# A change to a kernel

A Trainium2 kernel in raw Bass. Each change is traced through the code before it is run; then its result is given, and at the end why.

## The inputs

From the reference program:

~~~python
D_MODEL = 1024
BATCH = 1
SEQ = 256
DEPTH = 2
CHUNK = 64
Q_BLOCK = 128
N_A_LAYERS = DEPTH // 2
N_B_LAYERS = DEPTH - N_A_LAYERS
EPS = 1e-6
NEG = -1e30
A_HEADS = 16
A_HEAD_DIM = D_MODEL // A_HEADS
IDX_HEADS = 8
IDX_DIM = 64
TOPK_MAX = 256
A_IN_COLS = A_HEADS * A_HEAD_DIM + 2 * A_HEAD_DIM + IDX_HEADS * IDX_DIM + IDX_DIM + IDX_HEADS
N_BUCKETS = 32
MAX_DISTANCE = 128
B_HEADS = 16
QK_NOPE = 64
QK_ROPE = 32
QK_DIM = QK_NOPE + QK_ROPE
V_DIM = 64
KV_LORA = 256
Q_LORA = 384
ROPE_THETA = 10000.0
D_FF = 4 * D_MODEL
DEPTH_2 = 1
MLSTM_HEADS = 4
MLSTM_HEAD_DIM = D_MODEL // MLSTM_HEADS
MLSTM_WIDTH = MLSTM_HEADS * MLSTM_HEAD_DIM
MLSTM_CONV = 4
MLSTM_CHUNK = 128
ATTN_GROUPS = ((128, 1), (512, 4), (2048, 16))
ATTN_HEADS_PER_GROUP = 8
ATTN_HEAD_DIM = 64
ATTN_N_GROUPS = len(ATTN_GROUPS)
ATTN_HEADS = ATTN_N_GROUPS * ATTN_HEADS_PER_GROUP
ATTN_WIDTH = ATTN_HEADS * ATTN_HEAD_DIM
ATTN_OUT = ATTN_HEADS_PER_GROUP * ATTN_HEAD_DIM
ATTN_BLOCK = 128
def setup_inputs(seed=0):
    out = dict(first_inputs(seed))
    for name, value in second_inputs(seed + 1).items():
        if name != "x":
            out[name + "_2"] = value
    return out
def setup_inputs(seed=0):
    import zlib
    import numpy as np
    out = dict(_drawn_inputs(seed))
    spreads = {}
    factors = {'a_q_norm': 8.0,
     'a_k_norm': 8.0,
     'kv_norm': 8.0,
     'kv_lora_norm': 8.0,
     'k_norm': 8.0,
     'b_attn_norm': 8.0,
     'b_q_lora_norm': 8.0,
     'b_q_norm': 8.0,
     'norm_mix_g_2': 8.0,
     'conv_b_2': 200.0,
     'mlstm_norm_g_2': 47.006,
     'norm_ffn_g_2': 6.544,
     'rel_bias_2': 2.9,
     'norm_final_g_2': 20.171}
    for name, (base, spread) in spreads.items():
        noise = np.random.default_rng([zlib.crc32(name.encode()), seed]).standard_normal(out[name].shape)
        drawn = base * np.exp(spread * noise) if base else spread * noise
        out[name] = __import__('jax').numpy.asarray(drawn.astype(out[name].dtype))
    for name, factor in factors.items():
        out[name] = (out[name] * factor).astype(out[name].dtype)
    return out
~~~

## The kernel

This version passes the check below. Parts that the changes do not touch are left out, as marked.

~~~python
from contextlib import ExitStack
import math
import numpy as np
import concourse.bass as bass
from concourse import mybir
F32 = mybir.dt.float32
F32R = mybir.dt.float32r
BF16 = mybir.dt.bfloat16
ALU = mybir.AluOpType
ACT = mybir.ActivationFunctionType
AX = mybir.AxisListType.X
P = 128
SEQ = 256
NB = SEQ // P
D = 1024
KT = D // P
# ... lines 17 to 25 left out
QK_DIM = NOPE + ROPE
# ... lines 27 to 38 left out
V_LKV, V_LQ, V_ML, V_AQ, V_AK, V_BK, V_BQ, V_CB = 56, 58, 61, 69, 70, 71, 72, 73
V_CW = 89
V_ROWS = V_CW + 64
N_RAW, N_SPLIT = 2, 3
SLOT = 2048
# ... lines 44 to 74 left out
    later = np.where(r[:, None] > r[None, :], np.float32(NEG), np.float32(0))
# ... lines 76 to 81 left out
def program(nc, t):
# ... lines 83 to 87 left out
    with ctx:
        sb("fill_front", [P, 96])
        raw = [sb(f"raw{i}", [P, SLOT]) for i in range(N_RAW)]
        whi = [sb(f"whi{i}", [P, SLOT], F32R) for i in range(N_SPLIT)]
        wlo = [sb(f"wlo{i}", [P, SLOT], F32R) for i in range(N_SPLIT)]
        hres = sb("hres", [P, NB, D])
        xA = sb("xA", [P, 2, KT, SEQ], F32R)
# ... lines 95 to 97 left out
        ident = sb("ident", [P, P])
# ... lines 99 to 110 left out
        st = sb("st", [P, 496])
# ... lines 112 to 118 left out
        psum = ctx.enter_context(nc.psum_tensor("psum", [P, 8, 512], F32))
# ... lines 120 to 123 left out
        def area(at, *dims, rows=P):
            n = int(np.prod(dims))
            v = arena[0:rows, at:at + n]
            if len(dims) == 2:
                v = v.rearrange("p (a b) -> p a b", b=dims[1])
            if len(dims) == 3:
                v = v.rearrange("p (a b c) -> p a b c", b=dims[1], c=dims[2])
            return v
# ... lines 132 to 134 left out
        done = {}
        def plan(name, events):
            s = sem(name)
            for n, e in enumerate(events):
                assert e not in done, e
                done[e] = (s, n + 1)
            return s
        chunks = []
        def add(name, loads, n, lo="pool", down=None):
            chunks.append({"name": name, "loads": loads, "n": n, "lo": lo, "down": down})
            return len(chunks) - 1
        def kview(w):
            return w.rearrange("(k p) n -> p k n", p=P)
        w_in = kview(t["a_w_in"][0])
        w_in2 = kview(t["w_in_2"][0])
        def cols(name, w, c0, n, k=KT, lo="pool"):
            add(name, [(0, k, n, 0, n, w[:, :, c0:c0 + n])], k * n, lo)
        def rows(name, w, k0, k, n, lo="pool", down=None):
            add(name, [(0, k, n, 0, n, w[:, k0:k0 + k, :])], k * n, lo, down)
# ... lines 154 to 157 left out
        cols("qi1", w_in, A_QI + 256, 256, lo="dve")
        for j in range(2):
            for half in range(2):
# ... lines 161 to 167 stand in the diff
        def mlp_chunks(i):
            first_of[f"mlp{i}"] = len(chunks)
            n = D_FF // STEP
# ... lines 171 to 235 left out
        NC = len(chunks)
        index = {c["name"]: n for n, c in enumerate(chunks)}
        raw_sem = [sem(f"weights_landed{i}") for i in range(N_RAW)] + [sem(f"down_weights_landed{i}") for i in range(2)]
        raw_sem += [sem(f"first_weights_landed{i}") for i in range(3)]
        raw_sem += [sem(f"latent_weights_landed{i}") for i in range(3)]
        hi_sem = sem("weight_high_ready")
        pool_high = ("wo1", "wo2", "bo0", "bo1", "bo2")
        lo_sem = {"pool": sem("weight_low_ready_pool"), "dve": sem("weight_low_ready_dve")}
        landed, count = [0] * NC, [0] * (N_RAW + 8)
# ... lines 245 to 247 left out
        high, raw_of, split_of = [0] * NC, [0] * NC, [None] * NC
        prev_raw, prev_split = [None] * NC, [None] * NC
        last_raw, last_split = {}, {}
        n_ring, n_high, at_split, turn_of = 0, 0, N_SPLIT - 1, None
        for c in range(NC):
# ... lines 253 to 255 left out
            else:
# ... lines 257 to 269 left out
                split_of[c] = at_split
                prev_split[c] = last_split.get(at_split)
                last_split[at_split] = c
                low_n[chunk["lo"]] += 1
                low[c] = low_n[chunk["lo"]]
            prev_raw[c] = last_raw.get(raw_of[c])
# ... lines 276 to 282 stand in the diff
        def along(values, i):
            d = values[1] - values[0]
            assert all(b - a == d for a, b in zip(values, values[1:])), values
            return i * d + values[0]
        full_sem = [sem(f"bank{b}_full") for b in range(8)]
        read_sem = [sem(f"bank{b}_read") for b in range(8)]
        uses = [0] * 8
        full, read, bank = {}, {}, {}
# ... lines 291 to 342 left out
        plan("a_keys_normed", ["A.kdup"])
        plan("a_queries_normed", ["A.qn0", "A.qn1"])
        plan("keys_chosen", ["A.sel0", "A.sel1"])
# ... lines 346 to 351 stand in the diff
        plan("latent_high_ready", ["B.z0.hi", "B.z1.hi", "B.z2.hi", "B.cT0.hi", "B.cT1.hi"])
        plan("latent_low_ready", ["B.z0.lo", "B.z1.lo", "B.z2.lo"])
# ... lines 354 to 416 left out
            return sum(4 * (n - 1) + 1 for t_, n in down_steps.items() if t_ < s) + 4 * p + k
        NM = D_FF // STEP
# ... lines 419 to 426 stand in the diff
        off_c = area(18960, 512, rows=24)
        casts = area(19984, 2, P)
        relb = area(20240, 64, rows=32)
        half_buf, sum_buf, sqr_buf = area(4096, 2, 512), area(5120, 512), area(5632, 512)
        B = {"k": area(0, NB, 2048), "q": area(4096, NB, 2048), "v": area(8192, NB, 1024),
             "kT": area(10240, 16, SEQ), "qT": area(14336, 16, SEQ), "ckv": area(18432, NB, 288),
             "R": area(19008, NB, 2 * ROPE), "Ra": area(19136, NB, 2 * ROPE), "Rb": area(19264, NB, 2 * ROPE),
# ... lines 434 to 450 left out
        raw_bufs = [raw[0][:, :], raw[1][:, :], down_raw[:, 0:SLOT], area(16384, SLOT),
# ... lines 452 to 458 left out
        fin_g = area(19456, D)
        scaled_part = raw[0][:, 0:1536].rearrange("p (a n) -> p a n", n=512)
        fin = area(10240, NB, D)
        seven = {"M1": (4, 1, 0), "M2": (3, 3, 2), "M3": (2, 7, 1), "M4": (1, 2, 6),
                 "M5": (5, 4, 3), "M6": (6, 5, 5), "M7": (7, 6, 4)}
        SEVEN = ("M1", "M6", "M7", "M5", "M2", "M3", "M4")
# ... lines 465 to 470 stand in the diff
        mden, mrec, msum, mmu, mvar = (st[:, 232:240], st[:, 240:248], st[:, 248:256],
                                       st[:, 256:264], st[:, 264:272])
        mrstd = st[:, 272:280]
        krs = st[:, 280:282]
        late_scale = st[:, 282:284]
        top8 = st[:, 288:296]
# ... lines 477 to 486 left out
        def f(ap):
            return ap.bitcast(F32)
# ... lines 489 to 511 left out
        def toep_c(eng, h):
            src = skew_c.ap()[h::G_HEADS].rearrange("g p s -> p g s")
            eng.dma_start(C["toep"][:, h % 2, :].rearrange("p (g s) -> p g s", s=SEQ), src).then_inc(s_toep[h % 2], 16)
        block = ctx.enter_context(nc.Block())
        @block.tensor
        def _(pe):
            def open_bank(name, b):
                if uses[b]:
                    pe.wait_ge(read_sem[b], uses[b])
                uses[b] += 1
                bank[name], full[name], read[name] = b, (full_sem[b], uses[b]), (read_sem[b], uses[b])
                return psum[:, b, :]
            def close_bank(ins, name):
                ins.then_inc(full[name][0], 1)
            def weights(c):
                pe.wait_ge(lo_sem[chunks[c]["lo"]], low[c])
# ... lines 528 to 578 left out
            def open_residual(tag, quarters):
                for b in quarters:
                    open_bank(f"{tag}.res{b}", res_banks.get(tag, (0, 1, 2, 3))[b])
            def residual_step(tag, j, x, ready, quarters=(0, 1, 2, 3)):
                names = [f"{tag}.res{i}" for i in range(4)]
                c = index[f"{tag}{j}"]
                weights(c)
                pe.wait_ge(*ready(j))
                ins = down_products(c, lambda k, blk: x[:, 0, 2 * j + k, blk * P:blk * P + P],
                                    lambda k, blk: x[:, 1, 2 * j + k, blk * P:blk * P + P],
                                    j == 0, j == 3, names if j == 3 else None,
                                    banks=res_banks.get(tag, (0, 1, 2, 3)), quarters=quarters)
                if 3 not in quarters:
                    return
                if j < 3:
                    ins.then_inc(step_sem, 1)
                    steps[0] += 1
                    chunk_done[c] = (step_sem, steps[0])
                else:
                    chunk_done[c] = full[names[3]]
            def last_residual_step(tag, n, x, ready):
                residual_step(tag, 3, x, ready, (0, 2, 1))
                late_transposes(n, tag, 0)
                residual_step(tag, 3, x, ready, (3,))
            def transposed(name, b, tiles):
                out = open_bank(name, b)
                for n, src in enumerate(tiles):
                    m = src.shape[1]
                    ins = nc.tensor.transpose(out[0:m, n * P:n * P + P], src, ident[:, :])
                close_bank(ins, name)
# ... lines 609 to 621 left out
            def wait_read(name):
                pe.wait_ge(*read[name])
# ... lines 624 to 699 left out
            def mlp(i):
# ... lines 701 to 706 left out
                    pe.wait_ge(lo_sem[chunks[c]["lo"]], lo_count)
# ... lines 708 to 718 left out
                def down_step(c, h_count, lo_count, j3, start, last):
                    pe.wait_ge(lo_sem[chunks[c]["lo"]], lo_count)
# ... lines 721 to 752 left out
            def attention(L, logits, vcol, tag, between):
                S = A if L == "A" else B
                def turned(h):
                    pe.wait_ge(*(done[f"A.h{h}.exp"] if L == "A" else read[f"B.h{h}.S"]))
                    src = S["P"][:, h % 4, :]
                    transposed(f"{L}.h{h}.T", 6 + h % 2, [src[:, 0:128], src[:, 128:256], src[:, 256:384]])
                def outputs(h):
                    g, at = h // 4, (h % 4) * 64
                    if h % 4 == 0:
                        open_bank(f"{L}.o{g}", g % 2)
                    wait_read(f"{L}.h{h}.T")
                    pt = S["PT"][:, h % 2, :]
                    o0, o1 = psum[:, g % 2, at:at + 64], psum[:, g % 2, 256 + at:256 + at + 64]
                    nc.tensor.matmul(o0, pt[:, 0:128], vcol(0, h), start=True, stop=True)
                    nc.tensor.matmul(o1, pt[:, 128:256], vcol(0, h), start=True, stop=False)
                    ins = nc.tensor.matmul(o1, pt[:, 256:384], vcol(1, h), start=False, stop=True)
                    if h % 4 == 3:
                        close_bank(ins, f"{L}.o{g}")
# ... lines 771 to 774 left out
                def product(j, quarters):
                    residual_step(tag, j, xA, lambda j: read[f"{L}.oT{j}"], quarters)
# ... lines 777 to 801 left out
                open_residual(tag, (1, 3))
                product(0, (1, 3))
                outputs(15)
                product(1, (0, 1, 2))
                out_turned(3)
# ... lines 807 to 812 stand in the diff
                nc.tensor.matmul(psum[:, 7, 0:P], ones_sq[:, :], ones_sq[:, :], start=True, stop=True)
            pe.wait_ge(s_ident, 16)
            pe.wait_ge(s_gain, 16)
            out = open_bank("gain_a", 7)
            ins = nc.tensor.transpose(out[:, 0:KT], scales[0:KT, 0, :], ident[0:KT, 0:KT])
            close_bank(ins, "gain_a")
# ... lines 819 to 832 left out
            low_ready = norm_tile("A")
            tokens = [(out[:, blk * 256:blk * 256 + 200], slice(blk * P, blk * P + P)) for blk in range(NB)]
            for part in range(2):
                if part:
                    pe.wait_ge(hi_sem, high[c])
                for blk, (o, t_) in enumerate(tokens):
                    for k in range(4 * part, 4 * part + 4):
                        pe.wait_ge(*done[f"A.hi{k}"])
                        nc.tensor.matmul(o, xA[:, 0, k, t_], hi[:, k, :], start=k == blk == 0, stop=False,
                                         skip_group_check=True)
# ... lines 843 to 846 left out
            for o, t_ in tokens:
                for k in range(KT):
                    ins = nc.tensor.matmul(o, xA[:, 0, k, t_], lo[:, k, :], start=False, stop=k == KT - 1,
                                           skip_group_check=True)
# ... lines 851 to 859 left out
            def dots(heads, banks):
                for h, b in zip(heads, banks):
                    open_bank(f"A.dots{h}", b)
                for two in (heads[0:2], heads[2:4]):
                    for blk, c0, w in ((0, 0, 128), (1, 128, 256)):
                        for h in two:
                            r0 = (h % 2) * 64
# ... lines 867 to 881 left out
            def queries(j, banks, before_last=None):
                for part in range(2):
# ... lines 884 to 900 left out
                    else:
                        ins.then_inc(step_sem, 1)
                        steps[0] += 1
                        chunk_done[c] = (step_sem, steps[0])
# ... lines 905 to 924 left out
            pe.wait_ge(*done["A.ident"])
            def logits_a(i):
                pair = (2 * i, 2 * i + 1)
                for h in pair:
                    open_bank(f"A.h{h}.S", logit_bank[h % 4])
                for blk, c0, w in ((0, 0, 128), (1, 128, 256)):
                    for h in pair:
                        r0 = (h % 2) * 64
# ... lines 933 to 939 left out
            logits_a(0)
            logits_a(1)
            pe.wait_ge(s_const, 16 * N_CONST)
            out = open_bank("tab_c", 1)
            nc.tensor.matmul(out[0:24, :], relb[:, 16:40], one_hot_c, start=True, stop=False)
            ins = nc.tensor.matmul(out[0:24, :], ident[0:24, 0:24], off_c, start=False, stop=True)
            close_bank(ins, "tab_c")
            def between_a(i, part):
                if (i, part) == (1, 0):
                    query_transposes(1, (6, 7))
# ... lines 950 to 956 stand in the diff
            outs = [open_bank(f"B.z{nt}", nt) for nt in range(3)]
            for part in range(2):
# ... lines 959 to 971 left out
                else:
                    ins.then_inc(step_sem, 1)
                    steps[0] += 1
                    chunk_done[c] = (step_sem, steps[0])
            outs = []
            for part in range(2):
# ... lines 978 to 996 left out
                else:
                    ins.then_inc(step_sem, 1)
                    steps[0] += 1
                    chunk_done[c] = (step_sem, steps[0])
# ... lines 1001 to 1066 left out
            def logits_b(h):
# ... lines 1068 to 1074 left out
                ins = nc.tensor.matmul(out[:, 0:512].rearrange("p (a b) -> p a b", b=256)[:, :, 0:128], ident_bf[:, :],
                                       chunk_mask[:, :].unsqueeze(1).to_broadcast([P, 2, P]), start=False, stop=True,
                                       skip_group_check=True)
# ... lines 1078 to 1161 left out
            def decay_bank(h):
# ... lines 1163 to 1165 left out
                ins = nc.tensor.matmul(out[:, 0:512].rearrange("p (a b) -> p a b", b=256)[:, :, 0:128], ident_bf[:, :],
                                       later_mask[:, :].unsqueeze(1).to_broadcast([P, 2, P]), start=False, stop=True,
                                       skip_group_check=True)
# ... lines 1169 to 1222 left out
            def outputs_c(i):
# ... lines 1224 to 1235 left out
                for blk in range(NB):
                    for h in pair:
                        r0, c = (h % 2) * 64, blk * 8 + h
                        ins = nc.tensor.matmul(out[r0:r0 + 64, SEQ + blk * P:SEQ + blk * P + P],
                                               den[:, c:c + 1].to_broadcast([P, 64]), ident[:, :], start=True, stop=True,
                                               skip_group_check=True)
# ... lines 1242 to 1281 left out
                pe.wait_ge(lo_sem[chunks[c]["lo"]], lo_count)
# ... lines 1283 to 1326 left out
        def _(sp):
# ... lines 1328 to 1338 left out
                    semaphore, values = lo_sem[chunks[users[0]]["lo"]], [low[x] for x in users]
# ... lines 1340 to 1373 left out
            behind = {"qi1": "qi0", "q0b": "qi1", "q1a": "q0a", "q1b": "q0b"}
            while c < NC:
                name = chunks[c]["name"]
                if name in behind:
                    x = index[behind[name]]
                    sp.wait_ge(raw_sem[raw_of[x]], landed[x])
                if name == "wo1":
                    sp.wait_ge(*full["vecs"])
                    sp.wait_ge(s_skew, 16)
                    sp.dma_start(A["toep"], skew_a.ap().rearrange("h p s -> p h s")).then_inc(s_toep_a, 16)
# ... lines 1384 to 1425 left out
        def _(pool):
# ... lines 1427 to 1430 left out
            def run(ins, then=None):
                if then is None:
                    n_pool[0] += 1
                    then = (pool_step, n_pool[0])
                ins.then_inc(then[0], 1)
                pool.wait_ge(*then)
            T = nc.gpsimd.tensor_tensor
# ... lines 1438 to 1464 left out
            def square_queries(j):
                for blk in range(NB):
                    pool.wait_ge(*read[f"uq{j}.{blk}"])
                    q = B["q"][:, blk, 512 * j:512 * j + 512].rearrange("p (h d) -> p h d", d=P)[:, :, 0:QK_DIM]
                    run(T(B["nextsq" if j else "qsq"][:, blk, :].rearrange("p (h d) -> p h d", d=QK_DIM), q, q, ALU.mult), done[f"B.qsq{j}{blk}"])
            def scale_queries(j):
                pool.wait_ge(*done[f"A.q.rs{j}"])
                for blk in range(NB):
# ... lines 1473 to 1481 stand in the diff
                    rotate_key()
                if chunks[c]["name"] == "uq1":
                    square_queries(0)
                if chunks[c]["name"] == "uq2":
                    scale_rotated()
                if chunks[c]["name"] == "uq3":
# ... lines 1488 to 1494 left out
                if chunks[c]["name"] in pool_high:
                    pool.wait_ge(raw_sem[raw_of[c]], landed[c])
                    pool.wait_ge(*chunk_done[prev_split[c]])
                    for at in range(0, n, 1024):
                        run(nc.gpsimd.tensor_copy(whi[split_of[c]][:, at:at + 1024], raw_bufs[raw_of[c]][:, at:at + 1024]))
                else:
                    pool.wait_ge(hi_sem, high[c])
# ... lines 1502 to 1505 left out
                ins.then_inc(lo_sem["pool"], 1)
# ... lines 1507 to 1522 left out
        def _(act):
            n_act = [0]
            def run(out, in_, func, then=None, **kw):
                ins = nc.scalar.activation(out, in_, func, **kw)
                if then is None:
                    n_act[0] += 1
                    then = (act_step, n_act[0])
                ins.then_inc(then[0], 1)
                act.wait_ge(*then)
            next_split = [0]
            def split_one(c, landed_value, done_pair):
                act.wait_ge(raw_sem[raw_of[c]], landed_value)
# ... lines 1535 to 1537 left out
                nc.scalar.activation(whi[split_of[c]][:, 0:n], raw_bufs[raw_of[c]][:, 0:n], ACT.Copy).then_inc(hi_sem, 1)
            def split_static(c):
                split_one(c, landed[c], None if prev_split[c] is None else chunk_done[prev_split[c]])
            def down_high(s, p, loop=None, parts=("raw", "sum")):
# ... lines 1542 to 1544 left out
                if p == down_steps[s] - 1:
                    act.wait_ge(raw_sem[raw_of[c]], landed[c])
                    act.wait_ge(seven_done, sums_count(s, p - 2))
                    nc.scalar.activation(down_hi[p % 2][:, 0:SLOT], raw_bufs[raw_of[c]], ACT.Copy).then_inc(down_high_raw, 1)
                    return
                if "raw" in parts:
                    act.wait_ge(raw_sem[raw_of[c]], count(lambda x: landed[down_chunk(s, x)]))
# ... lines 1552 to 1591 left out
            def final_norm():
                for b in range(NB):
# ... lines 1594 to 1598 left out
                    run(sd[:, b:b + 1], ss4[:, 2 * b + 1:2 * b + 2], ACT.Sqrt, done[f"Z.sd{b}"],
                        bias=ms[:, b:b + 1], scale=1.0 / D)
# ... lines 1601 to 1623 left out
            def high(name, out, src_name):
# ... lines 1625 to 1666 left out
            act.dma_start(ident[:, :], t["c_ident"]).then_inc(s_ident, 16)
# ... lines 1668 to 1674 left out
            for k in range(KT):
# ... lines 1676 to 1679 left out
                nc.scalar.activation(xA[:, 0, k, :], psum[:, k % 4, (k // 4) * 256:(k // 4) * 256 + 256], ACT.Copy,
                                     scale=gain_a[:, k:k + 1]).then_inc(done[f"A.hi{k}"][0], 1)
# ... lines 1682 to 1684 left out
            act.wait_ge(raw_sem[0], landed[0])
            nc.scalar.activation(whi[0][:, 800:1600], raw[0][:, 800:1600], ACT.Copy).then_inc(hi_sem, 1)
            c = index["qi0"]
            act.wait_ge(raw_sem[raw_of[c]], landed[c])
            run(whi[split_of[c]][:, 0:1024], raw_bufs[raw_of[c]][:, 0:1024], ACT.Copy, done["A.qi0"])
            nc.scalar.activation(whi[split_of[c]][:, 1024:SLOT], raw_bufs[raw_of[c]][:, 1024:SLOT], ACT.Copy).then_inc(hi_sem, 1)
# ... lines 1691 to 1730 left out
            def query_root(j):
                act.wait_ge(*done[f"A.q.ms{j}"])
                to, of = [v.rearrange("p (a h) -> p a h", h=16)[:, :, 8 * j:8 * j + 8] for v in (hd, hs)]
# ... lines 1734 to 1746 left out
            query_root(1)
            def out_high(L, g):
                act.wait_ge(*full[f"{L}.oT{g}"])
# ... lines 1750 to 1760 stand in the diff
                        split_to(f"{tag}{split_at[h]}")
                    act.wait_ge(*(read[f"A.h{h}.S"] if L == "A" else done[f"B.h{h}.max"]))
# ... lines 1763 to 1780 stand in the diff
                split_to(f"{tag}3")
                out_high(L, 3)
            def between_a(h):
                if h == 2:
                    query_turned(2)
                if h == 4:
                    act.wait_ge(*full["tab_c"])
                    run(lrow_c, psum[0:24, bank["tab_c"], :], ACT.Copy, read["tab_c"])
                    act.dma_start(tab_c.ap(), lrow_c).then_inc(s_tab, 16)
# ... lines 1790 to 1793 left out
            for g, (x, v) in enumerate(((xB, V_B), (xA, V_KV))):
                for k in range(KT):
# ... lines 1796 to 1802 left out
                    nc.scalar.activation(x[:, 0, k, :], psum[:, late_bank["B"][2 * (k // 4) + k % 2], at:at + 256],
                                         ACT.Copy, scale=vec(v + k)).then_inc(done[f"B.{'qk'[g]}hi{k}"][0], 1)
# ... lines 1805 to 1837 left out
            def key_root(g):
                for blk in range(NB):
                    act.wait_ge(*done[f"B.ksum{g}{blk}"])
                    c = 16 * g + 8 * blk
                    run(khd[:, c:c + 8], khs[:, c:c + 8], ACT.Sqrt, done[f"B.k.sd{g}"] if blk else None,
                        bias=kbase[:, blk:blk + 1], scale=1.0 / QK_DIM)
            def keys_turned(u):
                act.wait_ge(*full[f"B.kT{u}"])
                run(B["kT"][:, 2 * u:2 * u + 2, :], bank_view(f"B.kT{u}", B["kT"][:, 0:2, :]), ACT.Copy, read[f"B.kT{u}"],
                    scale=vec(V_BK))
# ... lines 1848 to 1952 left out
            def mlstm_tail(h):
                act.wait_ge(*done[f"C.rec{h}"])
                for blk in range(NB):
                    run(C["hm"][:, blk, h * 256:h * 256 + 256], psum[:, bank[f"C.n{h}{blk}"], 0:256], ACT.Copy,
                        read[f"C.n{h}{blk}"], scale=mrec[:, blk * 4 + h:blk * 4 + h + 1],
                        accum_out=msum[:, blk * 4 + h:blk * 4 + h + 1])
                act.wait_ge(*done[f"C.mu{h}"])
                for blk in range(NB):
                    run(C["junk"], C["hm"][:, blk, h * 256:h * 256 + 256],
                        ACT.Square, done["C.var"] if h == M_HEADS - 1 and blk else None,
                        bias=mmu[:, blk * 4 + h:blk * 4 + h + 1], accum_out=mvar[:, blk * 4 + h:blk * 4 + h + 1])
# ... lines 1964 to 1982 left out
            def exponentials(h):
                for b, (c0, w) in enumerate(((0, 384), (384, 768))):
                    act.wait_ge(*done[f"C.h{h}.max{b}"])
                    p, at = C["P"][:, h % 2, c0:c0 + w], 2 * (h % 2) + b
                    run(p, p, ACT.Exp, done[f"C.h{h}.exp{b}"], bias=nmx[:, at:at + 1],
                        accum_out=den[:, b * 8 + h:b * 8 + h + 1])
# ... lines 1989 to 2089 left out
        def _(dve):
            n_dve = [0]
            V = nc.vector
            def run(ins, then=None):
                if then is None:
                    n_dve[0] += 1
                    then = (dve_step, n_dve[0])
                ins.then_inc(then[0], 1)
                dve.wait_ge(*then)
# ... lines 2099 to 2105 stand in the diff
            def low_of(name):
                low_part(index[name])
            def low_loop(cs, r):
                low_part(cs[0], along([high[c] for c in cs], r))
# ... lines 2110 to 2118 left out
            def weight_sums(s, p, loop=None):
# ... lines 2120 to 2125 left out
                dve.wait_ge(raw_sem[raw_of[c]], along(at, loop[1]) if loop else at[0])
# ... lines 2127 to 2130 left out
            def sum_low(s, p, loop=None):
                at = [sums_count(s, x) for x in (loop[0] if loop else (p,))]
                dve.wait_ge(down_high_sum, along(at, loop[1]) if loop else at[0])
                V.tensor_tensor(down_lo[p % 2][:, 1536:3584], wsum.rearrange("p a n -> p (a n)"),
                                f(down_hi[p % 2][:, 1536:3584]), ALU.subtract).then_inc(down_low_sum, 1)
            def raw_low(s, p, loop=None):
# ... lines 2137 to 2139 left out
                V.tensor_tensor(down_lo[p % 2][:, 0:n], raw_bufs[N_RAW + p % 2][:, a:a + n], f(down_hi[p % 2][:, 0:n]),
                                ALU.subtract).then_inc(down_low_raw, 1)
            def hidden_rest(s, p, loop=None):
# ... lines 2143 to 2145 left out
                V.tensor_tensor(hidden_lo[p % 2][:, v], hidden[:, v], f(hidden_hi[p % 2][:, v]),
                                ALU.subtract).then_inc(hidden_low, 1)
# ... lines 2148 to 2242 left out
            def mlp(i, before_it):
# ... lines 2244 to 2247 left out
                def step(r_count, h_count, before, j2, j3, splits):
# ... lines 2249 to 2258 left out
                    V.tensor_tensor(xC[:, 1024 * j3 + 512:1024 * j3 + 1024], sqr_buf,
                                    f(xC[:, 1024 * j3:1024 * j3 + 512]), ALU.subtract).then_inc(hlo_done, 1)
# ... lines 2261 to 2292 left out
            dve.wait_ge(hi_sem, high[c])
            V.tensor_tensor(wlo[split_of[c]][:, 1024:SLOT], raw_bufs[raw_of[c]][:, 1024:SLOT], f(whi[split_of[c]][:, 1024:SLOT]),
                            ALU.subtract).then_inc(lo_sem["dve"], 1)
# ... lines 2296 to 2303 left out
            kvw, kn = A["kvw"], A["kdup"]
# ... lines 2305 to 2325 left out
            score = A["score"]
# ... lines 2327 to 2347 left out
            for blk, w in ((0, 128), (1, 256)):
                s_ = score[:, blk, 0:w]
                run(V.memset(score[0:CHUNK, blk, w - CHUNK:w], NEG))
                for turn in range(TOPK // 8):
# ... lines 2352 to 2354 left out
                    if blk and turn == 2:
                        query_sum(0, 0)
                        query_sum(0, 1)
# ... lines 2358 to 2368 stand in the diff
                                      bk(f"{L}.o{g}", 0, 512).rearrange("p (h d) -> p h d", d=64),
                                      up2(rden[:, g * 8:g * 8 + 8], 64), ALU.mult)
                run(ins, read[f"{L}.o{g}"])
            def out_low(L, g):
                hi_lo = [xA[:, i, 2 * g:2 * g + 2, :].rearrange("p a b -> p (a b)") for i in range(2)]
                dve.wait_ge(*done[f"{L}.oT{g}.hi"])
# ... lines 2375 to 2411 stand in the diff
            query_sum(1, 0)
            min_a(0)
            query_sum(1, 1)
# ... lines 2415 to 2421 stand in the diff
            run(V.tensor_scalar(turn_tab[:, :], turn_tab[:, :], vec(V_BQ), None, ALU.mult), done["B.turn"])
            mlp(0, "wo")
            low_of("dqa")
            for i in range(4):
                residual_add("M0", i)
            for g, (x, v) in enumerate(((xB, V_B), (xA, V_KV))):
                for k in range(KT):
                    dve.wait_ge(*done[f"B.{'qk'[g]}hi{k}"])
                    b, at = 2 * (k // 4) + k % 2, ((k % 4) // 2) * 256
                    V.scalar_tensor_tensor(x[:, 1, k, :], psum[:, late_bank["B"][b], at:at + 256], vec(v + k),
                                           f(x[:, 0, k, :]), ALU.mult, ALU.subtract).then_inc(
# ... lines 2433 to 2502 left out
            def max_b(h):
                dve.wait_ge(*full[f"B.h{h}.S"])
# ... lines 2505 to 2650 left out
            def logit_max(h):
                toep = C["toep"][:, h % 2, :]
# ... lines 2653 to 2744 left out
            def product(p, loop=None):
                dve.wait_ge(gu_full, count(lambda x: 2 * x + 2, p, loop))
                dve.wait_ge(silu_done, count(lambda x: x + 1, p, loop))
                if p:
                    dve.wait_ge(hidden_low, count(lambda x: whole_count(2, x - 1), p, loop))
                V.tensor_tensor(hidden[:, 0:512], psum[:, (6, 7)[p] if p < 2 else 0, :], gate_buf,
                                ALU.mult).then_inc(hidden_step, 1)
                dve.wait_ge(hidden_step, count(lambda x: hidden_count(2, x, 1), p, loop))
# ... lines 2753 to 2818 left out
~~~

## The check

Each version is built for the chip and then run in the instruction-level simulator with its race detector on. The run must end, and the outputs must be finite and agree with the reference within bounds. A version can fail by a data race, a semaphore race, a deadlock, NaN or inf, wrong values, a read of memory that it has not written, or a refusal by the build. The simulator fills memory that was never written with NaN and refuses most reads of bytes that still belong to an earlier tile.

## Change 1, to the kernel above

~~~diff
--- before.py
+++ after.py
@@ -161,7 +161,7 @@
                 add(f"q{j}{'ab'[half]}", [(0, 4, 512, 0, 512, w_in[:, 4 * half:4 * half + 4, A_Q + 512 * j:A_Q + 512 * j + 512])],
                     SLOT, "dve" if j == half == 0 else "pool")
         for j in range(4):
-            rows(f"wo{j}", kview(t["a_w_o"][0]), 2 * j, 2, D, lo="dve" if j == 3 else "pool")
+            rows(f"wo{j}", kview(t["a_w_o"][0]), 2 * j, 2, D, lo="dve" if j >= 2 else "pool")
         up = [kview(t["mlp_w_up"][i]) for i in range(2)]
         down = [kview(t["mlp_w_down"][i]) for i in range(2)]
         first_of = {}
@@ -276,7 +276,8 @@
             last_raw[raw_of[c]] = c
             count[raw_of[c]] += 16 * len(chunk["loads"])
             landed[c] = count[raw_of[c]]
-        act_turns = {"A": (7, 10, 13), "B": (1, 7, 10, 13)}
+        act_pairs = (3, 5, 7)
+        act_turns = {"B": (1, 7, 10, 13)}
         chunk_done = {}
         step_sem = sem("chunk_read")
         steps = [0]
@@ -346,6 +347,9 @@
         plan("key_mask_ready", ["A.mask0", "A.mask1"])
         plan("identity_cast", ["A.ident"])
         plan("a_exp_ready", [f"A.h{h}.exp" for h in range(16)])
+        plan("a_factor_ready", [f"A.rden{i}" for i in range(8)])
+        plan("a_weights_normed", [f"A.h{h}.nrm" for h in range(16)])
+        pool_high_ready = plan("pool_high_ready", ["wo2.hi"])
         plan("b_row_max", [f"B.h{h}.max" for h in range(16)])
         plan("b_input_high_ready", [f"B.{g}hi{k}" for g in "qk" for k in range(KT)])
         plan("b_input_low_ready", [f"B.qlo{k}" for k in range(KT)] + [f"B.klo{k}" for k in (0, 1, 4, 5)])
@@ -419,8 +423,8 @@
         A = {"q": area(0, NB, 1024), "sq": area(2048, NB, 1024), "qT": area(4096, KT, SEQ),
              "qiT": area(6144, 4, SEQ), "kiT": area(7168, SEQ), "kvw": area(7424, NB, 200),
              "kid": area(7824, NB, 128), "kdup": area(8080, NB, 128), "kT": area(8336, SEQ),
-             "score": area(8592, NB, SEQ), "P": area(9104, 4, 384), "PT": area(10640, 2, 384),
-             "o": area(12304, 4, 512), "toep": area(14352, 16, SEQ)}
+             "score": area(8592, NB, SEQ), "P": area(9104, 6, 384), "PT": area(12304, 4, 384),
+             "toep": area(14352, 16, SEQ)}
         vrows = area(14352, 2, P)
         lrow_a, lrow_c = area(14608, 512, rows=16), area(19472, 512, rows=24)
         one_hot_a, one_hot_c = area(15632, 512, rows=32), area(18448, 512, rows=32)
@@ -465,6 +469,7 @@
         ss4, sd, rs, ms = st[:, 314:318], st[:, 2:4], st[:, 4:6], st[:, 0:2]
         spare, floor_a = st[:, 320:321], st[:, 321:322]
         hs, hd, hr = st[:, 8:40], st[:, 40:72], st[:, 72:104]
+        row_mins = st[:, 104:120]
         mx, nmx, den, rden = st[:, 104:112], st[:, 112:120], st[:, 120:152], st[:, 152:184]
         gain_a, far = st[:, 184:192], st[:, 192:193]
         acol, ecol = st[:, 216:224], st[:, 224:232]
@@ -807,6 +812,47 @@
                 product(1, (3,))
                 product(2, (0, 1, 2, 3))
                 last_residual_step(tag, "M0" if L == "A" else "M1", xA, lambda j: read[f"{L}.oT{j}"])
+            def attention_pairs(logits, value, tag, between):
+                def turned(h):
+                    pe.wait_ge(*done[f"A.h{h}.nrm"])
+                    src = A["P"][:, h % 6, :]
+                    transposed(f"A.h{h}.T", 6 + h % 2, [src[:, 0:128], src[:, 128:256], src[:, 256:384]])
+                def outputs(i):
+                    g, at, pair = i // 2, (i % 2) * 256, (2 * i, 2 * i + 1)
+                    if i % 2 == 0:
+                        open_bank(f"A.oT{g}", g % 2)
+                    for h in pair:
+                        wait_read(f"A.h{h}.T")
+                    for k, c0, w, p0 in ((0, 0, 256, 0), (1, 128, 128, 256)):
+                        for h in pair:
+                            r0 = (h % 2) * 64
+                            ins = nc.tensor.matmul(psum[r0:r0 + 64, g % 2, at + c0:at + c0 + w], value(k),
+                                                   A["PT"][:, h % 4, p0:p0 + w], start=k == 0, stop=k == 1,
+                                                   skip_group_check=True)
+                    if i % 2:
+                        close_bank(ins, f"A.oT{g}")
+                def product(j, quarters):
+                    residual_step(tag, j, xA, lambda j: read[f"A.oT{j}"], quarters)
+                for i in range(7):
+                    between(i, 0)
+                    if i < 6:
+                        logits(i + 2)
+                    turned(2 * i)
+                    if i:
+                        outputs(i - 1)
+                    turned(2 * i + 1)
+                    if i == 6:
+                        open_residual(tag, (0, 2))
+                        product(0, (0, 2))
+                turned(14)
+                outputs(6)
+                turned(15)
+                open_residual(tag, (1, 3))
+                product(0, (1, 3))
+                outputs(7)
+                product(1, (0, 1, 2, 3))
+                product(2, (0, 1, 2, 3))
+                last_residual_step(tag, "M0", xA, lambda j: read[f"A.oT{j}"])
             logit_bank = (4, 5, 2, 3)
             pe.wait_ge(*done["ones"])
             for _ in range(8):
@@ -950,7 +996,7 @@
                 if (i, part) == (2, 0):
                     wait_read("A.qT2")
                     wait_read("A.qT3")
-            attention("A", logits_a, lambda s, h: A["kvw"][:, s, 64:128], "wo", between_a)
+            attention_pairs(logits_a, lambda s: A["kvw"][:, s, 64:128], "wo", between_a)
             mlp(0)
             for half in range(2):
                 late_transposes("B", "M0", half)
@@ -1473,9 +1519,46 @@
                     q = A["q"][:, blk, 512 * j:512 * j + 512].rearrange("p (h d) -> p h d", d=A_DIM)
                     run(nc.gpsimd.tensor_tensor(q, q, up2(hr[:, blk * 16 + 8 * j:blk * 16 + 8 * j + 8], A_DIM), ALU.mult),
                         done[f"A.qn{j}"] if blk else None)
+            def norm_weights(i):
+                pool.wait_ge(*done[f"A.rden{i}"])
+                for h in (2 * i, 2 * i + 1):
+                    for blk, c0, w in ((0, 0, 128), (1, 128, 256)):
+                        at = (h // 4) * 8 + blk * 4 + h % 4
+                        p = A["P"][:, h % 6, c0:c0 + w]
+                        ins = nc.gpsimd.tensor_scalar(p, p, rden[:, at:at + 1], None, ALU.mult)
+                        if blk:
+                            ins.then_inc(done[f"A.h{h}.nrm"][0], 1)
+            def high_piece(c, at, n):
+                return nc.gpsimd.tensor_copy(whi[split_of[c]][:, at:at + n], raw_bufs[raw_of[c]][:, at:at + n])
+            def low_piece(c, at, n):
+                return T(wlo[split_of[c]][:, at:at + n], raw_bufs[raw_of[c]][:, at:at + n],
+                         f(whi[split_of[c]][:, at:at + n]), ALU.subtract)
+            def split_started(name):
+                c = index[name]
+                pool.wait_ge(raw_sem[raw_of[c]], landed[c])
+                pool.wait_ge(*chunk_done[prev_split[c]])
+                return c
+            def weighted_heads():
+                norm_weights(0)
+                c = split_started("wo1")
+                for i in range(1, 3):
+                    run(high_piece(c, 1024 * (i - 1), 1024))
+                    norm_weights(i)
+                for i in range(3, 7):
+                    ins = low_piece(c, 512 * (i - 3), 512)
+                    if i == 6:
+                        ins.then_inc(lo_sem["pool"], 1)
+                    norm_weights(i)
+                norm_weights(7)
+                c = split_started("wo2")
+                run(high_piece(c, 0, 1024))
+                run(high_piece(c, 1024, 1024), done["wo2.hi"])
             for c in range(NC):
                 if chunks[c]["name"] in ("wo0", "wo1"):
                     scale_queries(int(chunks[c]["name"][2]))
+                if chunks[c]["name"] == "wo1":
+                    weighted_heads()
+                    continue
                 if chunks[c]["name"] == "dqb":
                     turn_tables()
                 if chunks[c]["name"] == "ukv1":
@@ -1750,11 +1833,16 @@
                 v = xA[:, 0, 2 * g:2 * g + 2, :]
                 run(v, bank_view(f"{L}.oT{g}", v), ACT.Copy, done[f"{L}.oT{g}.hi"])
             def turned(L, h):
-                S = A if L == "A" else B
                 act.wait_ge(*full[f"{L}.h{h}.T"])
-                run(S["PT"][:, h % 2, :], psum[:, bank[f"{L}.h{h}.T"], 0:384], ACT.Copy, read[f"{L}.h{h}.T"])
+                run(B["PT"][:, h % 2, :], psum[:, bank[f"{L}.h{h}.T"], 0:384], ACT.Copy, read[f"{L}.h{h}.T"])
+            def turned_pair(i):
+                for h in (2 * i, 2 * i + 1):
+                    act.wait_ge(*full[f"A.h{h}.T"])
+                ins = nc.scalar.activation(A["PT"][:, (2 * i) % 4:(2 * i) % 4 + 2, :], psum[:, 6:8, 0:384], ACT.Copy)
+                ins.then_inc(read[f"A.h{2 * i}.T"][0], 1)
+                ins.then_inc(read[f"A.h{2 * i + 1}.T"][0], 1)
             def heads(L, tag, between, behind=0):
-                split_at = {"A": {6: 1, 10: 2}, "B": {5: 0, 8: 1, 11: 2}}[L]
+                split_at = {"A": {}, "B": {5: 0, 8: 1, 11: 2}}[L]
                 for h in range(16):
                     between(h)
                     if h in split_at:
@@ -1763,18 +1851,22 @@
                     for blk, c0, w in ((0, 0, 128), (1, 128, 256)):
                         at, c = (h // 4) * 8 + blk * 4 + h % 4, (h % 4) * 2 + blk
                         if L == "A":
-                            run(A["P"][:, h % 4, c0:c0 + w], A["P"][:, h % 4, c0:c0 + w], ACT.Exp,
-                                done[f"A.h{h}.exp"] if blk else None, bias=mx[:, c:c + 1], scale=-1.0,
+                            c = (h % 8) * 2 + blk
+                            run(A["P"][:, h % 6, c0:c0 + w], A["P"][:, h % 6, c0:c0 + w], ACT.Exp,
+                                done[f"A.h{h}.exp"] if blk else None, bias=row_mins[:, c:c + 1], scale=-1.0,
                                 accum_out=den[:, at:at + 1])
                         else:
                             run(B["P"][:, h % 4, c0:c0 + w], psum[:, bank[f"B.h{h}.S"], c0:c0 + w], ACT.Exp,
                                 read[f"B.h{h}.S"] if blk else None, bias=nmx[:, c:c + 1],
                                 scale=hr[:, blk * 16 + h:blk * 16 + h + 1], accum_out=den[:, at:at + 1])
-                    if L == "A" and h - 2 in act_turns["A"]:
-                        turned("A", h - 2)
-                    if h - behind in (8, 12):
+                    if L == "A" and h % 2 and (h - 3) // 2 in act_pairs:
+                        turned_pair((h - 3) // 2)
+                    if L == "A" and h in (7, 11):
+                        out_high(L, (h - 7) // 4)
+                    if L == "B" and h - behind in (8, 12):
                         out_high(L, (h - behind - 8) // 4)
                 if L == "A":
+                    turned_pair(7)
                     act.wait_ge(s_tab, 32)
                     shift_rows(tab_c, skew_c, 24)
                 out_high(L, 2)
@@ -2099,7 +2191,10 @@
             def bk(name, c0, c1, rows_=P):
                 return psum[0:rows_, bank[name], c0:c1]
             def low_part(c, hi_value=None):
-                dve.wait_ge(hi_sem, high[c] if hi_value is None else hi_value)
+                if c == index["wo2"]:
+                    dve.wait_ge(*done["wo2.hi"])
+                else:
+                    dve.wait_ge(hi_sem, high[c] if hi_value is None else hi_value)
                 n = chunks[c]["n"]
                 V.tensor_tensor(wlo[split_of[c]][:, 0:n], raw_bufs[raw_of[c]][:, 0:n], f(whi[split_of[c]][:, 0:n]),
                                 ALU.subtract).then_inc(lo_sem["dve"], 1)
@@ -2358,11 +2453,38 @@
                     if blk and turn == 3:
                         query_factor(0)
             def turned(L, h):
-                S = A if L == "A" else B
                 dve.wait_ge(*full[f"{L}.h{h}.T"])
-                run(V.tensor_copy(S["PT"][:, h % 2, :], bk(f"{L}.h{h}.T", 0, 384)), read[f"{L}.h{h}.T"])
+                run(V.tensor_copy(B["PT"][:, h % 2, :], bk(f"{L}.h{h}.T", 0, 384)), read[f"{L}.h{h}.T"])
+            def turned_pair(i):
+                for h in (2 * i, 2 * i + 1):
+                    dve.wait_ge(*full[f"A.h{h}.T"])
+                if i in act_pairs:
+                    return
+                ins = V.tensor_copy(A["PT"][:, (2 * i) % 4:(2 * i) % 4 + 2, :], psum[:, 6:8, 0:384])
+                ins.then_inc(read[f"A.h{2 * i}.T"][0], 1)
+                ins.then_inc(read[f"A.h{2 * i + 1}.T"][0], 1)
+            def weight_factor(i):
+                dve.wait_ge(*done[f"A.h{2 * i + 1}.exp"])
+                to, of = [v[:, (i // 2) * 8:(i // 2) * 8 + 8].rearrange("p (b h) -> p b h", h=4)[:, :, 2 * (i % 2):2 * (i % 2) + 2]
+                          for v in (rden, den)]
+                run(V.reciprocal(to, of), done[f"A.rden{i}"])
+            def head_pairs(row_min, between):
+                for i in range(8):
+                    for h in (2 * i + 4, 2 * i + 5):
+                        if h < 16:
+                            row_min(h)
+                    turned_pair(i)
+                    between(i)
+                    if i < 7:
+                        weight_factor(i + 1)
+                    if i in (4, 6):
+                        out_low("A", (i - 4) // 2)
+                low_of("wo2")
+                out_low("A", 2)
+                low_of("wo3")
+                out_low("A", 3)
             def normed_out(L, g):
-                S = A if L == "A" else B
+                S = B
                 dve.wait_ge(*full[f"{L}.o{g}"])
                 run(V.reciprocal(rden[:, g * 8:g * 8 + 8], den[:, g * 8:g * 8 + 8]))
                 ins = V.tensor_tensor(S["o"][:, g, :].rearrange("p (h d) -> p h d", d=64),
@@ -2375,37 +2497,31 @@
                 run(V.tensor_tensor(hi_lo[1], bk(f"{L}.oT{g}", 0, 512), f(hi_lo[0]), ALU.subtract), read[f"{L}.oT{g}"])
             def heads(L, row_min, between):
                 for h in range(16):
-                    if L == "B" and h == 0:
+                    if h == 0:
                         turned(L, 0)
-                    if L == "A" and h - 1 in act_turns[L]:
-                        dve.wait_ge(*full[f"A.h{h - 1}.T"])
                     if h < 13:
                         row_min(h + 3)
-                    if L == "A" and h == 8:
-                        out_low(L, 0)
-                    if h not in act_turns[L] and (L == "A" or h):
+                    if h not in act_turns[L] and h:
                         turned(L, h)
                     between(h)
                     if h in (5, 9, 13):
                         normed_out(L, (h - 5) // 4)
-                    if h == 12 or (h == 8 and L == "B"):
+                    if h in (8, 12):
                         out_low(L, (h - 8) // 4)
                 out_low(L, 2)
                 normed_out(L, 3)
-                if L == "A":
-                    low_of("wo3")
                 out_low(L, 3)
             dve.wait_ge(s_toep_a, 16)
             def min_a(h):
                 dve.wait_ge(*full[f"A.h{h}.S"])
                 for blk, c0, w in ((0, 0, 128), (1, 128, 256)):
-                    at = (h % 4) * 2 + blk
-                    run(V.tensor_tensor_reduce(out=A["P"][:, h % 4, c0:c0 + w], in0=bk(f"A.h{h}.S", c0, c0 + w),
+                    at = (h % 8) * 2 + blk
+                    run(V.tensor_tensor_reduce(out=A["P"][:, h % 6, c0:c0 + w], in0=bk(f"A.h{h}.S", c0, c0 + w),
                                                in1=A["toep"][:, h, 256 - w:256], scale=1.0, scalar=3e38,
-                                               op0=ALU.add, op1=ALU.min, accum_out=mx[:, at:at + 1]),
+                                               op0=ALU.add, op1=ALU.min, accum_out=row_mins[:, at:at + 1]),
                         read[f"A.h{h}.S"] if blk else None)
-            def between_a(h):
-                if h == 1:
+            def between_a(i):
+                if i == 0:
                     dve.wait_ge(*full["A.qT3"])
                     run(V.tensor_scalar(A["qT"][:, 6:8, :].rearrange("p a b -> p (a b)"), bk("A.qT3", 0, 512),
                                         vec(V_AQ), None, ALU.mult), read["A.qT3"])
@@ -2415,7 +2531,9 @@
             min_a(1)
             query_factor(1)
             min_a(2)
-            heads("A", min_a, between_a)
+            min_a(3)
+            weight_factor(0)
+            head_pairs(min_a, between_a)
             dve.wait_ge(s_const, 16 * N_CONST)
             run(V.tensor_copy(chunk_mask[:, :], casts[:, 0, :]))
             run(V.tensor_copy(later_mask[:, :], casts[:, 1, :]), done["cast"])
~~~

### Trace

1. Hunks in order.
 - `wo2` becomes a `lo="dve"` chunk.
 - `act_pairs = (3, 5, 7)` appears and `act_turns["A"]` goes.
 - Plans are added for `A.rden{i}` (8), `A.h{h}.nrm` (16) and `wo2.hi`.
 - `A["P"]` gets six slots, `A["PT"]` moves to 12304 with four slots, and `A["o"]` goes.
 - `row_mins` names st 104:120.
 - PE gets `attention_pairs`, with transposes in banks 6/7 and `A.oT{g}` in bank g%2.
 - Pool gets `weighted_heads`, which normalises P and splits `wo1` and the high part of `wo2`.
 - ACT gets `turned_pair` and loses the A entries of `split_at`.
 - DVE gets `wo2`'s low part, `weight_factor`, `turned_pair` and `head_pairs`.

2. Space. P is 9104 + 6*384 = 11408, exactly the old P plus the old PT (10640 to 11408). PT is 12304 + 1536 = 13840, inside the old `o` (12304 to 14352). No new bytes are taken. The new PT is written earlier in time than before. Whether a left-out area shares it that early is not printed.

3. Do the weight counters stay aligned? `low[c]` is numbered in chunk order per engine. DVE runs `low_of("wo2")`, then `low_of("wo3")`, which is that order. Pool increments for `wo0`, then on the last `wo1` piece (i == 6). Pool would treat `wo2` twice if its loop did not skip DVE chunks. `wo3` was already `dve` in the passing version, and the skip itself stands in left-out lines.

4. Was `wo0`'s high part made by the removed `split_to("wo1")` at h = 6? ACT at h == 2 calls `query_turned(2)`, fed by `query_transposes(1, (6, 7))`. Those queries come from Pool's `scale_queries(1)`, at `wo1`, after Pool's `wo0` turn waits `hi_sem`. If ACT made that high part only at h = 6, the earlier version would have stopped at h = 2. So `wo0` is split before the heads, and the removed calls named only `pool_high` chunks.

5. First trips. DVE runs `min_a(0)` to `min_a(3)`, then `weight_factor(0)`, which waits exp 1. Pool normalises heads 0 and 1. PE at i = 0 issues logits 4, 5, then T0 and T1. DVE `turned_pair(0)` reads both banks and raises both `read` values. PE at i = 1 then opens qT2/qT3 in 6 and 7; ACT h = 2 reads one, DVE `between(0)` the other. `weight_factor(1)` waits exp 3, which ACT reaches after h = 2. No cycle.

6. Middle trips.
 - PE i = 2: T4, `outputs(1)`, T5. This closes oT0, wanted by ACT after exp 7; exp 7 needs only `min_a(7)` at DVE i = 1.
 - PE i = 4: T8 opens bank 6 after ACT's `turned_pair(3)`, at h = 9 after exp 9. `nrm8` needs rden4, which needs exp 9. `outputs(3)` closes oT1 for ACT at h = 11.
 - PE i = 5: `outputs(4)` reopens bank 0 and waits the read of oT0, which DVE gives at i = 4 after exp 11. This holds.

7. Last trips. At i = 6 T12 waits ACT's pair 5 (h = 13, after exp 13). `outputs(5)` closes oT2 in bank 0. Then `open_residual(tag, (0, 2))`: could it reopen bank 0? That would wait oT2's read, which DVE gives only after T14, later on PE. `res_banks["wo"]` is not printed. The earlier order opened quarters (1, 3) just before `outputs(15)`, whose o3 occupied bank 1, so quarter 1 at least is not the default bank 1 and "wo" has its own entry. The logit banks 2 to 5 are free by then. Quarters 0 and 2 remain unseen. Next, `turned(14)` needs rden7, hence exp 15 and DVE's T12/T13. `outputs(6)` opens bank 1 after `out_low("A", 1)` at DVE i = 6. `outputs(7)` waits ACT's `turned_pair(7)`. ACT's `wo3` split needs, if its slot was `wo0`'s, `product(0, (1, 3))`, already issued ahead.

8. Buffer reuse. `min_a(2i+4)` writes the P slots of pair i-1; DVE waited `full` of both its transposes in `turned_pair(i-1)`, the early-return branch included. PT slots of pair i were pair i-2's, read by `outputs(i-2)` in PE iteration i-1, ahead of T(2i). The Trainium skill's TensorE page states that matmuls start and complete in program order, so `full` of T(2i) covers it. `row_mins` repeats every eight heads: `min_a(8)` follows the wait on exp 3.

9. Pool ordering. `norm_weights` increments only on the second block. Does that cover the first? The Trainium skill's TensorE page says GPSIMD is strict FIFO per Q7, and the GPSIMD page says an instruction completes only when all eight cores finish with writes drained. Each core has then finished its earlier share. The four low pieces follow the same rule; the high pieces each wait through `run`, so they are complete before being read. The GPSIMD page's warning about a different core's partitions does not bite, since these are elementwise. Operands are SBUF only, with a [P, 1] scalar.

10. Values. T's columns 0:256 hold keys 0 to 127 by all tokens, and 256:384 the second keys by tokens 128 to 255. `outputs` uses (0, 0, 256, 0) and (1, 128, 128, 256), which matches. Head h lands at partitions (h%2)*64, column (i%2)*256, giving feature h*64+d in tile order for wo. Shapes agree: lhsT [128, 64], output [64, 256].

11. PSUM bits. k = 0 of the even head clears quadrants 0 and 1, of the odd head 2 and 3; k = 1 then accumulates where the bits are set. The second pair's `start=True` clears bits in columns 0:256 too, but that pair's sums are finished and data is kept. Correct by the PSUM page's zero-region rule.

12. `weight_factor` slices base (i//2)*8, viewed (b, h), heads 2*(i%2) onwards. That equals `at` in exp and norm: head 6, blk 1 gives 8+4+2 = 14 in both.

13. `turned_pair` puts two `then_inc` on one instruction. The Trainium skill does not give a limit on updates. The two-bank read [P, 2, 384] stays inside 512 columns per bank, and PE writes neither bank before both reads count. The `read` semaphores alternate between ACT and DVE, but PE waits for each before reopening.

14. `wo2`: Pool writes the high part after `split_started`, then increments `wo2.hi` on the second half. DVE waits that before subtracting. `hi_sem` is not touched, so its counts hold.

15. Weighing: no printed line leads to a fault. Residual risks are `res_banks` against bank 0 (deadlock), the double increment (build) and unseen arena users. The riskiest new access is the P slot rewrite by `min_a`, closed by `dve.wait_ge(*full[f"A.h{h}.T"])`. The forecast is that the version passes.

Verdict before the run: it passes the check (chance of passing: 70 in 100).

### Result

The version was refused by the build.

~~~text
AssertionError: I-7379: 2 semaphore updates (bank6_read, bank7_read) on one instruction; bass accepts 1. The compiler would reject bank7_read. Put bank7_read on a later instruction.
  line 1605, in program: @block.scalar
  line 1882, in _: heads("A", "wo", between_a, 1)
  line 1863, in heads: turned_pair((h - 3) // 2)
  line 1843, in turned_pair: ins.then_inc(read[f"A.h{2 * i + 1}.T"][0], 1)
~~~

## Trying a fix

Steps 13 and 15 raised this risk: ACT's `turned_pair` chains `bank6_read` and `bank7_read` onto I-7379, where the build accepts 1 update. DVE's `turned_pair`, traced later, repeats the slip. Each needs one copy per head carrying that head's `read` increment; both `full` waits and the four PT slots stay.

~~~diff
--- before.py
+++ after.py
@@ -1839,7 +1839,7 @@
                 for h in (2 * i, 2 * i + 1):
                     act.wait_ge(*full[f"A.h{h}.T"])
-                ins = nc.scalar.activation(A["PT"][:, (2 * i) % 4:(2 * i) % 4 + 2, :], psum[:, 6:8, 0:384], ACT.Copy)
-                ins.then_inc(read[f"A.h{2 * i}.T"][0], 1)
-                ins.then_inc(read[f"A.h{2 * i + 1}.T"][0], 1)
+                for h in (2 * i, 2 * i + 1):
+                    nc.scalar.activation(A["PT"][:, h % 4, :], psum[:, bank[f"A.h{h}.T"], 0:384],
+                                         ACT.Copy).then_inc(read[f"A.h{h}.T"][0], 1)
             def heads(L, tag, between, behind=0):
                 split_at = {"A": {}, "B": {5: 0, 8: 1, 11: 2}}[L]
@@ -2461,7 +2461,6 @@
                 if i in act_pairs:
                     return
-                ins = V.tensor_copy(A["PT"][:, (2 * i) % 4:(2 * i) % 4 + 2, :], psum[:, 6:8, 0:384])
-                ins.then_inc(read[f"A.h{2 * i}.T"][0], 1)
-                ins.then_inc(read[f"A.h{2 * i + 1}.T"][0], 1)
+                for h in (2 * i, 2 * i + 1):
+                    V.tensor_copy(A["PT"][:, h % 4, :], bk(f"A.h{h}.T", 0, 384)).then_inc(read[f"A.h{h}.T"][0], 1)
             def weight_factor(i):
                 dve.wait_ge(*done[f"A.h{2 * i + 1}.exp"])
~~~

Each copy now reads one bank, writes slot `h % 4` and raises only that bank's `read` semaphore, so the totals stay at one per transpose. PE waits for both before `outputs`, and for the matching one before it reopens a bank. No space is added. The remaining risk is what the refusal hid: the DVE part not yet built, `res_banks` against bank 0 and left-out users of the arena. Recounting the waits shows no cycle, so passing is likelier than not. Chance of passing: 77 in 100.

The patched version passed the check.

The run confirms that one update per copy satisfies the build and that the patched version passes; it was not run on a chip. The patch cures the fault for the check, with no order added. It gives up the copy that took banks 6 and 7 in one instruction. The message offers another place, a later instruction, for the `bank7_read` update. The ACT and DVE hunks were not tested alone.

## Why change 1 failed

The builder's rule decides the case, and the message itself states it: "bass accepts 1". Before the change, the A branch of `turned` copied one head per instruction through `run`, whose single `then` pair makes one `then_inc`. One copy thus released one bank. The change joined the copies but kept a separate bank and a separate `read` pair for each head.

On a chip. The build refuses this version, so no program exists and nothing reaches a chip.

The trace in hindsight. Step 13 found the construct, "puts two `then_inc` on one instruction", and let it pass because it had found no limit, which took silence for permission. It then used the following sentences on bank extents and alternating semaphores, which do not answer the question. Step 15 named the double increment as a residual build risk, yet still forecast a pass. Its clause "no printed line leads to a fault" is false: the second `then_inc` in ACT's `turned_pair` is printed, and the build refused it. Its choice of the P slot rewrite as the riskiest new access drew attention away from that line.

The printed code gave a hint. Every printed `run` helper takes a single `then` pair and makes one `then_inc`. No other printed instruction carries two; the two `turned_pair` functions bypass `run` to add a second. That made it a new construct needing a rule, and the message supplies the limit.

Steps 8 and 15 rightly give the wait on `full[f"A.h{h}.T"]` as the guard on the P rewrite. That wait is printed in the DVE `turned_pair` before its early return, and the patched version keeps it.

To carry over. When a change merges two copies into one instruction, count the semaphore updates on the merged instruction: this builder accepts one, so the two resources need one shared counter, or one copy each, or the second update must go on a later instruction, as the message says.
